# A change to a kernel

A Trainium2 kernel in raw Bass. Each change is traced through the code before it is run; then its result is given, and at the end why.

## The inputs

From the reference program:

~~~python
D_MODEL = 1024
BATCH = 1
SEQ = 512
DEPTH = 1
GRID_W = 64
WIN_H_MAX = 8
WIN_W = 16
ATTN_HEADS = 8
ATTN_HEAD_DIM = 64
ATTN_WIDTH = ATTN_HEADS * ATTN_HEAD_DIM
DN_HEADS = 4
DN_HEAD_DIM = 128
DN_WIDTH = DN_HEADS * DN_HEAD_DIM
DN_CONV = 5
DN_CHUNK = 64
D_MIX = ATTN_WIDTH + DN_WIDTH
IN_COLS = 3 * ATTN_WIDTH + 4 * DN_WIDTH + 4 * DN_HEADS
N_GROUPS = 8
EXPERTS_PER_GROUP = 8
N_EXPERTS = N_GROUPS * EXPERTS_PER_GROUP
TOP_K_IN_GROUP = 2
D_EXPERT = D_MODEL // 4
MOE_BLOCK = 256
EPS = 1e-6
ML_HEADS = 4
ML_HEAD_DIM = 256
ML_W = ML_HEADS * ML_HEAD_DIM
ML_CHUNK = 64
SC_W = D_MODEL
CONV_K = 3
SB_HEADS = 16
SB_HEAD_DIM = 64
SB_W = SB_HEADS * SB_HEAD_DIM
SB_BLOCK = 128
N_BRANCH = 3
D_FF = 4 * D_MODEL
SPLIT_SIZES = (ML_W, ML_W, ML_W, ML_W, ML_HEADS, ML_HEADS,
               SC_W, SC_W, SC_W,
               SB_W, SB_W, SB_W,
               D_MODEL, D_MODEL, D_MODEL)
N_IN = sum(SPLIT_SIZES)
_drawn_inputs = setup_inputs
def setup_inputs(seed=0):
    out = dict(first_inputs(seed))
    for name, value in second_inputs(seed + 1).items():
        if name != "x":
            out[name + "_2"] = value
    return out
def setup_inputs(seed=0):
    import zlib
    import numpy as np
    out = dict(_drawn_inputs(seed))
    spreads = {}
    factors = {'ln1_g': 2.751,
     'attn_q_norm_g': 3.846,
     'attn_k_norm_g': 4.367,
     'attn_out_norm_g': 11.996,
     'dn_out_norm_g': 5.118,
     'ln2_g': 3.954,
     'router_group_b': 6.877,
     'router_expert_b': 4.398,
     'ml_norm_g_2': 149.328,
     'norm_mlp_g_2': 10.296,
     'norm_final_g_2': 23.435,
     'conv_w_2': 2.881,
     'w_sc_proj_2': 2.892,
     'w_sb_proj_2': 4.328}
    for name, (base, spread) in spreads.items():
        noise = np.random.default_rng([zlib.crc32(name.encode()), seed]).standard_normal(out[name].shape)
        drawn = base * np.exp(spread * noise) if base else spread * noise
        out[name] = __import__('jax').numpy.asarray(drawn.astype(out[name].dtype))
    for name, factor in factors.items():
        out[name] = (out[name] * factor).astype(out[name].dtype)
    return out
~~~

## The kernel

This version passes the check below. Parts that the changes do not touch are left out, as marked.

~~~python
from contextlib import contextmanager
import numpy as np
import concourse.bass as bass
from concourse import mybir
F32 = mybir.dt.float32
F32R = mybir.dt.float32r
I32 = mybir.dt.int32
U32 = mybir.dt.uint32
ALU = mybir.AluOpType
ACT = mybir.ActivationFunctionType
X_AXIS = mybir.AxisListType.X
P = 128
T = 512
TT = T // P
D = 1024
KT = D // P
EPS = 1e-6
HA, DA = 8, 64
GW, GH = 64, T // 64
WIN = 16
KROWS = 2 * GH - 2
HD, DD = 4, 128
CONV = 5
NG, EG = 8, 8
NE = NG * EG
DE = 256
SLOTS = 2 * T
BLK = 64
HM, DM = 4, 256
HS, DS = 16, 64
DFF = 4 * D
UNIT = 2048
UC = UNIT // KT
RAW = 4
SPLIT = 2
BIG = 1e30
# ... lines 37 to 43 stand in the diff
ROWS = {}
_n = 0
for _name, _w in (("a_log", 8), ("dt_bias", 8), ("rb", NG + NE), ("b_if", 8)):
    ROWS[_name] = _n
# ... lines 48 to 53 stand in the diff
         "ones": p >= 0 * f}
    return np.stack([m[k].astype(np.float32) for k in CONSTS], axis=1)
def build(nc, x_in, cols_in, rows_in, consts_in, bias_in, w_in, w_ab, w_out, w_router, w_gate, w_up, w_down,
          w_in2, w_gates2, w_ml, w_sc, w_sb, w_out2, w_up2, w_down2, gfin_in, out, upto=None, blk=BLK):
    stages = []
    BANK = 24
    holders = {}
    for i in range(3 * BANK):
        h = nc.alloc_semaphore(f"local{i}")
# ... lines 63 to 66 left out
    def local(name):
        k = len(stages)
        i = used.get(k, 0)
        used[k] = i + 1
        num = banks[k % 3][i]
        if num in holders:
            nc.release_semaphore(holders[num])
        holders[num] = nc.alloc_semaphore(name, num=num)
        return holders[num]
    def sem(name):
        return nc.alloc_semaphore(name)
# ... lines 78 to 86 left out
    o_w = o_p + 4608
    end = 229344
    KB = 1024
    def at(name, offset, shape, dt=F32):
        size = int(np.prod(shape[1:])) * 4
        assert offset % 32 == 0 and offset + size <= end, (name, offset, size, end)
        return nc.alloc_sbuf_tensor_at(name, shape, dt, offset=offset)
# ... lines 94 to 100 left out
    cols = at("cols", o_cols, [P, NCOLS])
    rows = at("rows", o_rows, [P, NROWS])
    assert o_rows + 4 * NROWS <= o_w
    act_hi = at("act_hi", o_a, [P, KT, T], F32R)
    act_lo = at("act_lo", o_a + 16 * KB, [P, KT, T], F32R)
    PS = nc.alloc_psum_tensor("PS", [P, 8, 512], F32)
    const = {n: consts[:, i, :] for i, n in enumerate(CONSTS)}
    ident, ones = const["ident"], const["ones"]
    def col(name, j=0):
        return cols[:, COLS[name] + j:COLS[name] + j + 1]
    def row(name, n):
# ... lines 112 to 114 left out
    raw_full = [sem(f"raw_full{i}") for i in range(RAW)]
    hi_ready, lo_ready = sem("hi_ready"), sem("lo_ready")
    pe_unit = sem("pe_unit")
    evac = {n: sem(f"{n}_evac") for n in ("act", "dve")}
    done = {n: sem(f"{n}_stage") for n in ("pe", "act", "dve", "pool")}
    steps = {n: sem(f"{n}_steps") for n in ("act", "dve", "pool")}
    passed = {n: sem(f"{n}_passed") for n in ("sp", "pe", "pool")}
    def pass_wait(eng, name):
        eng.sem_inc(passed[name], 1)
    s_load = sem("s_load")
    s_small = sem("s_small")
    small_uses = []
    s_out = sem("s_out")
    class Steps:
        def __init__(self, eng, name):
            self.eng, self.sem, self.n = eng, steps[name], 0
        def __call__(self, ins):
            ins.then_inc(self.sem, 1)
            self.n += 1
            return self.n
        def wait(self, n=None):
            self.eng.wait_ge(self.sem, self.n if n is None else n)
# ... lines 137 to 139 left out
    class Stream:
        n = 0
        left = {"act": 0, "dve": 0}
    def raw_slot(u):
        return u % RAW
    def load_unit(sp, u, u_reg, view, src):
# ... lines 146 to 151 left out
        dst = raw[:, raw_slot(u), :]
        if view:
            dst = dst.rearrange(view[0], **view[1])
        sp.dma_start(dst, src).then_inc(raw_full[raw_slot(u)], 16)
# ... lines 156 to 163 left out
    def split_hi(act, u, u_reg, uses, wide=False):
# ... lines 165 to 173 left out
        nc.scalar.activation(parts(u, wide)[0], raw[:, raw_slot(u), :], ACT.Copy).then_inc(hi_ready, 1)
# ... lines 175 to 182 left out
    def add_stage(**parts):
        if group:
            group[-1].append(parts)
        else:
            stages.append(parts)
# ... lines 188 to 196 left out
    def dense(tag, sources, mode, out_fn, by, acc_hi=act_hi, acc_lo=act_lo, loaded=0, lent=None, act_also=None, dve_also=None, pool_part=None):
# ... lines 198 to 263 left out
        def pe_part(pe):
# ... lines 265 to 267 left out
        def taker(eng, st, j):
            if half_of[j] is None:
                eng.wait_ge(pe_unit, u0 + j + 1)
                out_fn(eng, st, j, psum_of(j)).then_inc(evac[bys[j]], 1)
            elif half_of[j] == 1:
                eng.wait_ge(s_mid, mids[j])
                out_fn(eng, st, j, psum_of(j, 0), slice(0, 2)).then_inc(evac[bys[j]], 1)
                eng.wait_ge(pe_unit, u0 + j + 1)
                out_fn(eng, st, j, psum_of(j, 1), slice(2, 4)).then_inc(evac[bys[j]], 1)
# ... lines 277 to 284 left out
        def dve_part(dve, st):
            for j in range(n):
                u = u0 + j
                if bys[j] == "dve":
                    taker(dve, st, j)
                split_lo(dve, u + 2, u + 2)
                if dve_also:
                    dve_also(dve, st, j, counts[j])
        add_stage(sp=sp_part, pe=pe_part, act=act_part, dve=dve_part, **({"pool": pool_part} if pool_part else {}))
    def halves(w, c0, n):
# ... lines 295 to 301 stand in the diff
                for tt in range(TT):
                    last = nc.tensor.transpose(PS[:, bank + c % 8, tt * P:(tt + 1) * P], src_tile(tt, c), ident)
                last.then_inc(s_t, 1)
        s_h = local(f"{tag}_h")
        def act_part(act, st):
            for c in range(n_c):
# ... lines 308 to 314 stand in the diff
            for c in range(n_c):
                dve.wait_ge(s_h, c + 1)
                g = gain(c) if gain else 1.0
                nc.vector.scalar_tensor_tensor(dst_lo[:, c, :], PS[:, bank + c % 8, :], g, dst_hi[:, c, :].bitcast(F32),
                                               ALU.mult, ALU.subtract)
        add_stage(pe=pe_part, act=act_part, dve=dve_part)
    def normalise(tag, src, dst, ss, inv, width, scratch, eps_scale=None, extra=1.0):
        groups = src.shape[1]
        eps_scale = width if eps_scale is None else eps_scale
        s_sq, s_var, s_std = local(f"{tag}_sq"), local(f"{tag}_var"), local(f"{tag}_std")
        few = groups == TT and width == D
        chunks = 4
        gc = groups // chunks
        sc = scratch.rearrange("p (g w) -> p g w", w=width)
        def act_part(act, st):
            for i in range(chunks):
                if few:
                    if i < 2:
                        nc.scalar.activation(sc[:, i, :], src[:, i, :], ACT.Square, accum_out=ss[:, i:i + 1]).then_inc(s_sq, 1)
                else:
                    nc.scalar.activation(sc[:, i * gc:(i + 1) * gc, :], src[:, i * gc:(i + 1) * gc, :], ACT.Square).then_inc(s_sq, 1)
            act.wait_ge(s_var, 1)
            nc.scalar.activation(inv, ss, ACT.Sqrt).then_inc(s_std, 1)
        def dve_part(dve, st):
# ... lines 339 to 343 left out
            else:
                for i in range(chunks):
# ... lines 346 to 348 left out
            nc.vector.tensor_scalar(ss, ss, 1.0 / eps_scale, EPS, ALU.mult, ALU.add).then_inc(s_var, 1)
            dve.wait_ge(s_std, 1)
            st.then(nc.vector.reciprocal(inv, inv))
            if extra != 1.0:
                st.then(nc.vector.tensor_scalar(inv, inv, extra, None, ALU.mult))
            if few:
                for i in range(groups):
                    nc.vector.tensor_scalar(dst[:, i, :], src[:, i, :], inv[:, i:i + 1], None, ALU.mult)
            else:
# ... lines 358 to 365 stand in the diff
    def first_sp(sp):
        for tt in range(TT):
            sp.dma_start(x[:, tt, :], xv[:, tt, :]).then_inc(s_load, 16)
        sp.dma_start(consts[:, :, :], consts_in).then_inc(s_load, 16)
        sp.dma_start(cols[:, :], cols_in).then_inc(s_load, 16)
        sp.dma_start(rows[:, :], rows_in).then_inc(s_load, 16)
    s_bias = sem("s_bias")
# ... lines 373 to 379 stand in the diff
            split_hi(act, u, u, 1)
    def first_dve(dve, st):
# ... lines 382 to 387 stand in the diff
    q_tok = at("q_tok", o_b, [P, TT, 512])
    k_tok = at("k_tok", o_b + 8 * KB, [P, TT, 512])
    v_tok = at("v_tok", o_b + 16 * KB, [P, TT, 512])
    qT = at("qT", o_b + 24 * KB, [P, 4, T])
    kT = at("kT", o_w, [P, 4, T])
    mix = at("mix", o_m, [P, KT, T])
    sq_a = at("sq_a", o_m, [P, 2, TT * 512])
    stat_q = at("stat_q", o_w + 36 * KB, [P, 4, 32])
# ... lines 396 to 410 stand in the diff
        prob = at("prob", o_b + 8 * KB, [P, DEEP, 512])
        probT = at("probT", o_m, [P, DEEP, TT, P])
        o_tok = at("o_tok", o_b, [P, TT, 512])
        mx = at("mx", o_w + 40 * KB, [P, 32])
# ... lines 415 to 455 stand in the diff
            values(N - 2)
            values(N - 1)
        def act_part(act, st):
            def copy(u):
# ... lines 460 to 471 stand in the diff
                exponentials(u + 1)
                if u:
                    copy(u - 2)
                    copy(u - 1)
            copy(N - 2)
            copy(N - 1)
        def dve_part(dve, st):
            def head_out(h):
                dve.wait_ge(s_exp, TT * (h + 1))
                st.then(nc.vector.reciprocal(rinv[:, TT * h:TT * (h + 1)], rsum[:, TT * h:TT * (h + 1)]))
                dve.wait_ge(s_av, TT * (h + 1))
                nc.vector.tensor_tensor(o_tok[:, :, h * DA:(h + 1) * DA],
                                        PS[:, 6 + h % 2, 0:TT * DA].rearrange("p (t e) -> p t e", e=DA),
                                        rinv[:, TT * h:TT * (h + 1)].rearrange("p (t e) -> p t e", e=1).broadcast_to([P, TT, DA]),
                                        ALU.mult).then_inc(s_o, 1)
            dve.wait_ge(s_bias, 16)
            for u in range(N):
                h, i = divmod(u, TT)
# ... lines 490 to 505 stand in the diff
    sq_o = at("sq_o", o_b + 16 * KB, [P, TT * 512])
    ab_w = at("ab_w", o_b + 25 * KB, [P, KT, 16])
    def load_small(tag, w_dram, w_f32):
        small_uses.append(tag)
        add_stage(pool=lambda pool, st: pool.dma_start(w_f32[:, :, :], w_dram).then_inc(s_small, 16))
# ... lines 511 to 517 stand in the diff
    ab_wl = at("ab_wl", o_b + 26 * KB, [P, KT, 16], F32R)
    o_s = o_w + 36 * KB
    ab = at("ab", o_s, [P, TT, 16])
    def small_product(tag, w_f32, w_hi, w_lo, w_rows, n, dst):
        landed = (small_uses.index(tag) + 1) * 16
        s_wh, s_wl, s_p, s_r = local(f"{tag}_wh"), local(f"{tag}_wl"), local(f"{tag}_p"), local(f"{tag}_r")
        def act_part(act, st):
            act.wait_ge(s_small, landed)
            nc.scalar.activation(w_hi[:, :, :], w_f32[:, :, :], ACT.Copy).then_inc(s_wh, 1)
        def dve_part(dve, st):
# ... lines 528 to 532 left out
            nc.vector.tensor_copy(dst, PS[:, 6, 0:TT * n].rearrange("p (t n) -> p t n", n=n))
        def pe_part(pe):
# ... lines 535 to 543 left out
        add_stage(act=act_part, dve=dve_part, pe=pe_part)
    ab_rows = at("ab_rows", o_b + 27 * KB, [P, T])
    small_product("ab", ab_w, ab_wh, ab_wl, ab_rows, 16, ab[:, :, :])
    def dn_out_fn(eng, st, j, ps, ms=None):
# ... lines 548 to 566 left out
    def conv_stage():
        s_pads, s_c, s_g0, s_g1 = local("pads"), local("cv_c"), local("cv_g0"), local("cv_g1")
        def pool_part(pool, st):
            nc.gpsimd.memset(conv_in[:, :, 0:2], 0.0)
            nc.gpsimd.memset(conv_in[:, :, T + 2:T + 4], 0.0).then_inc(s_pads, 1)
        def convolve(dve, st, j):
            tiles = (2 * j, 2 * j + 1)
            for i in tiles:
                st(nc.vector.tensor_scalar(conv_o[:, i, :], conv_in[:, i, 0:T], col("conv", i * CONV), None, ALU.mult))
            for w in range(1, CONV):
                for i in tiles:
                    st.wait(st.n - 1 if w < CONV - 1 or i == tiles[0] else st.n)
                    last = nc.vector.scalar_tensor_tensor(conv_o[:, i, :], conv_in[:, i, w:w + T], col("conv", i * CONV + w),
                                                          conv_o[:, i, :], ALU.mult, ALU.add)
# ... lines 581 to 584 left out
        def dve_also(dve, st, j, left):
# ... lines 586 to 590 left out
            elif j <= 6:
                dve.wait_ge(evac["act"], left - 1)
# ... lines 593 to 598 left out
        def act_also(act, st, j, left):
            if j == 0:
                act.wait_ge(s_g0, 2)
                nc.scalar.activation(rates[:, :], row("a_log", 8), ACT.Exp).then_inc(s_g1, 1)
                nc.scalar.activation(t_c[:, :, :], t_b[:, :, :], ACT.Exp, scale=-1.0).then_inc(s_g1, 1)
                nc.scalar.activation(b_log[:, :, :], b_abs[:, :, :], ACT.Exp, scale=-1.0).then_inc(s_g1, 1)
                act.wait_ge(s_g1, 3)
                nc.scalar.activation(t_c[:, :, :], t_c[:, :, :], ACT.Ln, bias=1.0).then_inc(s_g1, 1)
                nc.scalar.activation(b_log[:, :, :], b_log[:, :, :], ACT.Ln, bias=1.0).then_inc(s_g1, 1)
# ... lines 608 to 618 left out
    def to_tokens():
        s_t, s_c = local("dt_t"), local("dt_c")
        def pe_part(pe):
# ... lines 622 to 629 left out
        def act_part(act, st):
            for u in range(3 * TT):
                act.wait_ge(s_t, u + 1)
                dst = (dq_tok, dk_tok, dv_tok)[u // TT]
                nc.scalar.activation(dst[:, u % TT, :], PS[:, u % 8, :], ACT.Copy).then_inc(s_c, 1)
        def pool_part(pool, st):
            for i, (n, m) in enumerate((("gt", -FAR), ("lt", -FAR), ("le", FAR), ("ge", FAR))):
                nc.gpsimd.tensor_scalar(far[:, i, :], const[n], m, -m, ALU.mult, ALU.add)
            nc.gpsimd.tensor_scalar(off16[:, :], const["diag16"], -1.0, 1.0, ALU.mult, ALU.add)
        add_stage(pe=pe_part, act=act_part, pool=pool_part)
# ... lines 640 to 659 left out
    def grams():
        s_g, s_gk = local("gr_g"), local("gr_gk")
        def pe_part(pe):
            for b, (rhs) in enumerate((dkT, dqT)):
                for h in range(HD):
                    for tt in range(TT):
# ... lines 666 to 668 left out
                        bank = (4 * b + h) % 6
# ... lines 670 to 679 left out
        def dve_part(dve, st):
# ... lines 681 to 688 left out
        add_stage(pe=pe_part, act=act_part, dve=dve_part)
# ... lines 690 to 707 left out
    def beta_exp():
        s_e = local("be_e")
        def act_part(act, st):
            nc.scalar.activation(t_a[:, :, :], gc[:, :, :], ACT.Exp).then_inc(s_e, 1)
        def dve_part(dve, st):
            dve.wait_ge(s_e, 1)
            nc.vector.tensor_tensor(bexp[:, :, :], t_a[:, :, :], beta[:, :, :], ALU.mult)
        add_stage(act=act_part, dve=dve_part)
    beta_exp()
    def delta():
# ... lines 718 to 811 left out
        def pe_part(pe):
# ... lines 813 to 829 left out
        def take(eng, who, a, s, hb):
# ... lines 831 to 835 left out
            for dst, how, b in mine:
                ps = PS[:, 3 * hb + b, :]
                out = flat(dst, hb)
                if who == "act":
                    nc.scalar.activation(out, ps, ACT.Copy).then_inc(s_ea, 1)
# ... lines 841 to 844 left out
                else:
                    nc.vector.scalar_tensor_tensor(dst[:, hb, :, :], ps.rearrange("p (a b) -> p a b", b=P), -1.0,
                                                   middle(ident, TT), ALU.mult, ALU.add).then_inc(s_ev, 1)
# ... lines 848 to 854 left out
        def act_decay(act, a, hb):
            act.wait_ge(s_dr, 2 * a.b + hb + 1)
            for tt in range(TT):
                last = nc.scalar.activation(a.lo_m[:, hb, tt, :], a.lo_m[:, hb, tt, :], ACT.Exp, scale=-1.0,
                                            bias=lnb[:, tt, a.dh[hb]:a.dh[hb] + 1])
            last.then_inc(s_de, 1)
        def act_query(act, a, hb):
            act.wait_ge(s_qr, 2 * a.b + hb + 1)
            nc.scalar.activation(flat(a.qkT, hb), flat(a.qkT, hb), ACT.Exp)
            nc.scalar.activation(flat(a.qeT, hb), PS[:, 6 + hb, :], ACT.Exp).then_inc(s_qe, 1)
        def act_last(act, a):
# ... lines 866 to 868 left out
            nc.scalar.activation(kdsc[:, e, :], kdsc[:, e, :], ACT.Exp).then_inc(s_kx, 1)
# ... lines 870 to 935 left out
        def dve_state(dve, a, n):
# ... lines 937 to 939 left out
            for hb in range(2):
# ... lines 941 to 947 left out
                dst = dn_o[:, tt, h * DD:(h + 1) * DD]
                if a.d == 0:
                    nc.vector.tensor_copy(dst, PS[:, 6 + hb, P:2 * P]).then_inc(s_oo, 1)
                else:
                    nc.vector.tensor_tensor(dst, dst, PS[:, 6 + hb, P:2 * P], ALU.add).then_inc(s_oo, 1)
        def dve_part(dve, st):
# ... lines 954 to 983 left out
        def pool_part(pool, st):
            for a in batches:
                for hb, h in enumerate(a.heads):
                    pool.wait_ge(s_qe, 2 * a.b + hb + 1)
                    nc.gpsimd.tensor_tensor(flat(a.qeT, hb), flat(a.qeT, hb), dqT[:, h, :], ALU.mult)
                    nc.gpsimd.tensor_tensor(flat(a.qkT, hb), flat(a.qkT, hb), KQ[:, h, :], ALU.mult).then_inc(s_qq, 1)
        add_stage(pool=pool_part, pe=pe_part, act=act_part, dve=dve_part)
# ... lines 991 to 996 left out
    def gate_z():
# ... lines 998 to 1000 left out
        def dve_part(dve, st):
            dve.wait_ge(s_z, 1)
            nc.vector.tensor_tensor(dn_n[:, :, :], dn_n[:, :, :], dn_z[:, :, :], ALU.mult)
        add_stage(act=act_part, dve=dve_part)
# ... lines 1005 to 1007 left out
    def split_into(tag, src, hi, lo):
        s_h = local(f"{tag}_h")
        def act_part(act, st):
            for c in range(0, KT, 2):
                nc.scalar.activation(hi[:, c:c + 2, :], src[:, c:c + 2, :], ACT.Copy).then_inc(s_h, 1)
        def dve_part(dve, st):
            for c in range(0, KT, 2):
                dve.wait_ge(s_h, c // 2 + 1)
                nc.vector.tensor_tensor(lo[:, c:c + 2, :], src[:, c:c + 2, :], hi[:, c:c + 2, :].bitcast(F32), ALU.subtract)
        add_stage(act=act_part, dve=dve_part)
# ... lines 1018 to 1037 left out
    KOV = SLOTS // blk
# ... lines 1039 to 1042 left out
    table = at("table", o_b + 15 * KB, [P, KOV, NE])
# ... lines 1044 to 1054 left out
    def route():
# ... lines 1056 to 1062 left out
        def pool_part(pool, st):
            nc.gpsimd.iota(iota[:, :], pattern=[[1, SLOTS]], base=0, channel_multiplier=0,
                           allow_small_or_imprecise_dtypes=True).then_inc(s_i, 1)
        def act_part(act, st):
            act.wait_ge(s_e0, 1)
            nc.scalar.activation(eg, tmp8, ACT.Exp).then_inc(s_e1, 1)
            act.wait_ge(s_e0, 2)
            nc.scalar.activation(e21, den, ACT.Exp).then_inc(s_e1, 1)
        def dve_part(dve, st):
# ... lines 1072 to 1123 left out
            kk = iota[:, 0:KOV].rearrange("p (k e) -> p k e", e=1).broadcast_to([P, KOV, NE])
# ... lines 1125 to 1135 left out
        def pe_part(pe):
# ... lines 1137 to 1145 left out
        add_stage(pool=pool_part, act=act_part, dve=dve_part, pe=pe_part)
# ... lines 1147 to 1152 left out
    def select():
        s_h, s_first = local("sl_h"), local("sl_first")
        def act_part(act, st):
            for tt in range(TT):
                nc.scalar.activation(tok_hi[:, tt, :], xn2[:, tt, :], ACT.Copy).then_inc(s_h, 1)
        def dve_part(dve, st):
            for tt in range(TT):
                dve.wait_ge(s_h, tt + 1)
# ... lines 1161 to 1167 left out
        def pool_part(pool, st):
            for tt in range(TT - 1):
                nc.gpsimd.tensor_scalar(sel_t[:, tt, :], iota[:, :], dest[:, 0, tt:tt + 1], None, ALU.is_equal).then_inc(s_first, 1)
        add_stage(act=act_part, dve=dve_part, pool=pool_part)
    select()
    def sort_tokens():
        s_b, s_e = local("so_b"), local("so_e")
        def pool_part(pool, st):
            nc.gpsimd.memset(sorted_h[:, :, SLOTS:SLOTS + blk], 0.0)
        def pe_part(pe):
# ... lines 1178 to 1186 left out
        def act_part(act, st):
            for u in range(2 * KT):
                c, half = divmod(u, 2)
                act.wait_ge(s_b, u + 1)
                nc.scalar.activation(sorted_h[:, c, half * 512:(half + 1) * 512], PS[:, u % 8, :], ACT.Copy,
                                     scale=col("ln2_i", c)).then_inc(s_e, 1)
        add_stage(pool=pool_part, pe=pe_part, act=act_part)
# ... lines 1194 to 1205 left out
    def experts():
# ... lines 1207 to 1238 left out
        last = At(NE // BODY, 0)
# ... lines 1240 to 1270 left out
        def pool_part(pool, st):
            nc.gpsimd.memset(st_hi[:, :, :, blk:P].bitcast(F32), 0.0)
            nc.gpsimd.memset(st_lo[:, :, :, blk:P].bitcast(F32), 0.0).then_inc(s_z, 1)
            def body(a):
                if a.had(2):
                    pool.wait_ge(pe_unit, a.e * 3 + (u0 - 5) if not a.first or a.e > 2 else u0 + 2)
                b = a.p % 2
                n = pool.value_load(start_i[0:1, bass.ds(a.e, 1)], min_val=0, max_val=SLOTS)
                src = sorted_h[:, :, bass.ds(n, blk)]
                nc.gpsimd.tensor_copy(st_hi[:, b, :, 0:blk], src).then_inc(s_cp, 1)
                pool.wait_ge(s_cp, a.e + 1)
                pass_wait(pool, "pool")
                nc.gpsimd.tensor_tensor(st_lo[:, b, :, 0:blk], src, st_hi[:, b, :, 0:blk].bitcast(F32), ALU.subtract).then_inc(s_stat, 1)
            each(pool, body)
# ... lines 1285 to 1305 left out
        def pe_part(pe):
# ... lines 1307 to 1338 left out
        def y_out(eng, a, half, s_y):
# ... lines 1340 to 1344 left out
            src, dst = PS[0:blk, 3 + 2 * b + half, :], y_sb[0:blk, slot, c]
# ... lines 1346 to 1369 left out
        def dve_part(dve, st):
# ... lines 1371 to 1388 left out
        add_stage(sp=sp_part, pool=pool_part, pe=pe_part, act=act_part, dve=dve_part)
# ... lines 1390 to 1396 left out
    def extra_blocks():
# ... lines 1398 to 1427 left out
        def pool_part(pool, st):
            def body(k):
                pool.wait_ge(s_gu, k + 1)
                n = pool.value_load(over_i[0:1, 1, bass.ds(k, 1)], min_val=0, max_val=SLOTS)
                nc.gpsimd.tensor_copy(ov_st[:, :, :], sorted_h[:, :, bass.ds(n, blk)]).then_inc(s_st, 1)
            each(pool, body)
        def pe_part(pe):
# ... lines 1435 to 1456 left out
        def act_part(act, st):
            def body(k):
# ... lines 1459 to 1461 left out
                nc.scalar.activation(ov_hT[:, :, 0:blk], PS[:, 2, 0:2 * blk].rearrange("p (j n) -> p j n", j=2), ACT.Copy).then_inc(s_ht, 1)
            each(act, body)
        def dve_part(dve, st):
# ... lines 1465 to 1472 left out
        add_stage(sp=sp_part, pool=pool_part, pe=pe_part, act=act_part, dve=dve_part)
# ... lines 1474 to 1476 left out
    def combine():
        s_gather, s_go = [sem(f"cb_g{tt}") for tt in range(TT)], sem("cb_go")
        def sp_part(sp):
            sp.drain().then_inc(s_go, 1)
        def pool_part(pool, st):
            for i in range(4):
                pool.wait_ge(y_store[i], NE // 4 * 16)
            pool.wait_ge(s_go, 1)
            for tt in range(TT):
                for k in range(2):
                    pool.indirect_dma_start(y_rows[:, k, tt, :], None, y_sorted[0:SLOTS, :],
                                            bass.IndirectOffsetOnAxis(ap=dest_u[:, k, tt:tt + 1], axis=0)).then_inc(s_gather[tt], 16)
        def dve_part(dve, st):
# ... lines 1490 to 1494 left out
        add_stage(sp=sp_part, pool=pool_part, dve=dve_part)
# ... lines 1496 to 1502 left out
    def hidden(tag, gain, also=lambda: None):
# ... lines 1504 to 1531 left out
    def ml_out(eng, st, j, ps, ms=None):
# ... lines 1533 to 1547 left out
    def ml_rows():
        s_a, s_e, s_l, s_t, s_r, s_b, s_f = (local("mr_" + n) for n in ("a", "e", "l", "t", "r", "b", "f"))
        def pool_part(pool, st):
            nc.gpsimd.memset(v_aug[:, :, :, DM:VA], 1.0)
        def dve_part(dve, st):
# ... lines 1553 to 1574 left out
        def act_part(act, st):
            act.wait_ge(s_a, 1)
            nc.scalar.activation(lt[:, :, :], lt[:, :, :], ACT.Exp, scale=-1.0).then_inc(s_e, 1)
            act.wait_ge(s_e, 1)
            nc.scalar.activation(lt[:, :, :], lt[:, :, :], ACT.Ln, bias=1.0).then_inc(s_e, 1)
            act.wait_ge(s_b, 2)
            for h in range(HM):
                nc.scalar.activation(Rb[:, h, :], PS[:, 2 + h, :], ACT.Copy).then_inc(s_f, 1)
# ... lines 1583 to 1585 left out
        def pe_part(pe):
# ... lines 1587 to 1599 left out
        add_stage(pool=pool_part, dve=dve_part, act=act_part, pe=pe_part)
    ml_rows()
    def ml_keys():
        s_t, s_c = local("mk_t"), local("mk_c")
        def pe_part(pe):
# ... lines 1605 to 1611 left out
        def act_part(act, st):
            for u in range(TT * HM):
                tt, h = divmod(u, HM)
                act.wait_ge(s_t, u + 1)
                nc.scalar.activation(kw[:, tt, h * DM:(h + 1) * DM], PS[:, u % 7, 0:DM], ACT.Copy, scale=wst[:, tt, h:h + 1]).then_inc(s_c, 1)
        add_stage(pe=pe_part, act=act_part)
# ... lines 1618 to 1623 left out
    def ml_pair(pair):
# ... lines 1625 to 1627 left out
        def pe_part(pe):
# ... lines 1629 to 1653 left out
        def act_part(act, st):
            for hb, h in enumerate(heads):
# ... lines 1656 to 1659 left out
                nc.scalar.activation(flat(sT, hb), flat(sT, hb), ACT.Exp, scale=-1.0).then_inc(s_ex, 1)
        def dve_part(dve, st):
# ... lines 1662 to 1695 left out
        add_stage(pe=pe_part, act=act_part, dve=dve_part)
# ... lines 1697 to 1711 left out
    def merge_with(sig, first, split=False):
# ... lines 1713 to 1731 left out
    def branches():
# ... lines 1733 to 1744 left out
                st(V.tensor_scalar(sc_c[:, c, :], sc_z[:, c, 0:T], col("conv2", 3 * c), None, ALU.mult))
# ... lines 1746 to 1748 left out
                    st(V.scalar_tensor_tensor(sc_c[:, c, :], sc_z[:, c, w:w + T], col("conv2", 3 * c + w), sc_c[:, c, :], ALU.mult, ALU.add))
# ... lines 1750 to 1753 left out
        def copy_to(dst, scale=1.0):
# ... lines 1755 to 1769 left out
        dense("branches", sources, modes, lambda eng, st, j, ps, *ms: fns[j](eng, st, js[j], ps, *ms), bys, his, los,
              pool_part=lambda pool, st: nc.gpsimd.memset(sc_z[:, :, 0:2], 0.0).then_inc(s_pad, 1))
# ... lines 1772 to 1782 left out
    def stick():
# ... lines 1784 to 1791 left out
        def pe_part(pe):
# ... lines 1793 to 1833 left out
        def act_part(act, st):
            def copy(h):
# ... lines 1836 to 1838 left out
                nc.scalar.activation(z_of(h)[:, T:NZ], zps[:, T:NZ], ACT.Copy).then_inc(s_zc, 1)
            def logs(h):
                act.wait_ge(s_ab, h + 1)
                nc.scalar.activation(l_of(h), l_of(h), ACT.Exp, scale=-1.0).then_inc(s_e, 1)
                act.wait_ge(s_e, h + 1)
                nc.scalar.activation(l_of(h), l_of(h), ACT.Ln, bias=1.0).then_inc(s_ln, 1)
            def weights(h):
                act.wait_ge(s_arg, h + 1)
                nc.scalar.activation(z_of(h), z_of(h), ACT.Exp).then_inc(s_A, 1)
            def out_y(h):
                act.wait_ge(s_av, h + 1)
                nc.scalar.activation(by_tok[:, :, h * DS:(h + 1) * DS], PS[:, 6 + h % 2, 0:TT * DS].rearrange("p (t e) -> p t e", e=DS),
                                     ACT.Copy).then_inc(s_y, 1)
# ... lines 1852 to 1866 left out
        def dve_part(dve, st):
# ... lines 1868 to 1894 left out
        add_stage(pe=pe_part, act=act_part, dve=dve_part)
# ... lines 1896 to 1902 left out
    def mlp():
# ... lines 1904 to 1921 left out
        def sp_part(sp):
            def body(c):
                for j in range(8):
                    s, u, _ = num(c, j)
                    if j < 4:
                        src = w_up2[:, bass.ds(c * D + j * UC, UC)].rearrange("(c p) n -> p c n", p=P)
                    else:
                        p, hf = divmod(j - 4, 2)
                        src = w_down2[bass.ds(c * D + hf * 512, 512), p * 512:(p + 1) * 512].rearrange("(c p) n -> p c n", p=P)
                    load_unit(sp, s, u, ("p (c n) -> p c n", dict(c=KT if j < 4 else KT // 2)), src)
            each(sp, body)
        def pe_part(pe):
# ... lines 1934 to 1988 left out
        def dve_part(dve, st):
# ... lines 1990 to 2011 left out
        add_stage(sp=sp_part, pe=pe_part, act=act_part, dve=dve_part)
# ... lines 2013 to 2015 left out
    s_gf = sem("gfin")
    normalise("nf", x[:, :, :], xn3[:, :, :], stat3[:, 0, :], stat3[:, 1, :], D, sq3[:, :])
    add_stage(pool=lambda pool, st: pool.dma_start(gfin[:, :], gfin_in).then_inc(s_gf, 16))
    s_fin = sem("fin")
# ... lines 2020 to 2022 left out
        for tt in range(TT):
            nc.vector.tensor_tensor(xn3[:, tt, :], xn3[:, tt, :], gfin[:, :], ALU.mult).then_inc(s_fin, 1)
    def final_sp(sp):
        for tt in range(TT):
# ... lines 2027 to 2029 left out
    add_stage(dve=final_dve, sp=final_sp)
    return_stages = stages if upto is None else stages[:upto]
    def close(eng, name, k):
        eng.drain().then_inc(done[name], 1)
# ... lines 2034 to 2073 left out
def lay_out(a):
    f = np.float32
    def by_partition(v, n):
        return np.asarray(v, f).reshape(n, P).T
    def by_rows(w):
        return w.reshape(KT, P, -1).transpose(1, 0, 2).copy()
    c = np.zeros((P, NCOLS), f)
    def put(name, block):
        c[:, COLS[name]:COLS[name] + block.shape[1]] = block
    put("ln1", by_partition(a["ln1_g"][0], KT))
    put("qg", np.concatenate([a["attn_q_norm_g"][0]] * 2)[:, None])
    put("kg", np.concatenate([a["attn_k_norm_g"][0]] * 2)[:, None])
    put("attn_out", by_partition(a["attn_out_norm_g"][0], 4))
    put("dn_out", np.asarray(a["dn_out_norm_g"][0])[:, None])
    put("ln2", by_partition(a["ln2_g"][0], KT))
    put("ln2_i", np.asarray(a["ln2_g"][0]).reshape(P, KT))
# ... lines 2090 to 2109 stand in the diff
        "x": np.asarray(a["x"]), "cols": c, "rows": np.broadcast_to(r, (P, NROWS)).copy(), "consts": constant_matrices(),
        "bias": bias, "w_in": w_in, "w_ab": by_rows(w_in[:, -16:]), "w_out": np.asarray(a["w_out"][0]),
        "w_router": by_rows(np.concatenate([np.asarray(a["router_group_w"][0]), np.asarray(a["router_expert_w"][0])], axis=1)),
        "w_gate": np.asarray(a["expert_w_gate"][0]), "w_up": np.asarray(a["expert_w_up"][0]), "w_down": np.asarray(a["expert_w_down"][0]),
        "w_in2": w_in2, "w_gates2": by_rows(w_in2[:, g0:g0 + 2 * HM]),
        "w_ml": np.asarray(a["w_ml_proj_2"][0]), "w_sc": np.asarray(a["w_sc_proj_2"][0]), "w_sb": np.asarray(a["w_sb_proj_2"][0]),
        "w_out2": np.asarray(a["w_out_2"][0]), "w_up2": np.asarray(a["w_up_2"][0]), "w_down2": np.asarray(a["w_down_2"][0]),
        "gfin": np.broadcast_to(np.asarray(a["norm_final_g_2"]), (P, D)).copy(),
    }
def kernel(**inputs):
# ... lines 2120 to 2123 left out
    args = [nc.dram_tensor(f"in_{n}", v.shape, F32, kind="ExternalInput").ap() for n, v in arrays.items()]
    args.append(nc.dram_tensor("out_y", (1, T, D), F32, kind="ExternalOutput").ap())
# ... lines 2126 to 2128 left out
~~~

## The check

Each version is built for the chip and then run in the instruction-level simulator with its race detector on. The run must end, and the outputs must be finite and agree with the reference within bounds. A version can fail by a data race, a semaphore race, a deadlock, NaN or inf, wrong values, a read of memory that it has not written, or a refusal by the build. The simulator fills memory that was never written with NaN and refuses most reads of bytes that still belong to an earlier tile.

## Change 1, to the kernel above

~~~diff
--- before.py
+++ after.py
@@ -37,7 +37,7 @@
 COLS = {}
 _n = 0
 for _name, _w in (("ln1", KT), ("qg", 1), ("kg", 1), ("attn_out", 4), ("dn_out", 1), ("ln2", KT), ("ln2_i", KT),
-                  ("mix2", KT), ("ml", KT), ("mlp2", KT), ("conv", 12 * CONV), ("conv2", KT * 3)):
+                  ("mix2", KT), ("ml", KT), ("mlp2", KT), ("conv", 12 * CONV), ("conv2", KT * 3), ("token", TT)):
     COLS[_name] = _n
     _n += _w
 NCOLS = _n
@@ -48,6 +48,8 @@
     _n += _w
 NROWS = _n
 CONSTS = ("ident", "le", "ge", "lt", "gt", "diag16", "ones")
+KEY_FROM, KEY_N = (0, 1, 3, 5), (3, 4, 4, 3)
+BIAS_OF, BIAS_AT = (0, 1, 1, 2), (0, 192, 448, 640)
 def constant_matrices():
     p, f = np.arange(P)[:, None], np.arange(P)[None, :]
     m = {"ident": p == f, "le": p <= f, "ge": p >= f, "lt": p < f, "gt": p > f, "diag16": p // 16 == f // 16,
@@ -295,7 +297,7 @@
         return [w[r * 512:(r + 1) * 512, c0 + 512 * p:c0 + 512 * (p + 1)] for p in range(n // 2) for r in range(2)]
     def slabs(w, c0, n):
         return [w[:, c0 + UC * j:c0 + UC * (j + 1)] for j in range(n)]
-    def transposes(tag, src_tile, gain, n_c=KT, dst_hi=act_hi, dst_lo=act_lo, dst_f32=None, bank=0):
+    def transposes(tag, src_tile, gain, n_c=KT, dst_hi=act_hi, dst_lo=act_lo, dst_f32=None, bank=0, placed=None):
         s_t = local(f"{tag}_t")
         def pe_part(pe):
             for c in range(n_c):
@@ -308,7 +310,10 @@
                 act.wait_ge(s_t, c + 1)
                 dst = dst_f32[:, c, :] if dst_f32 is not None else dst_hi[:, c, :]
                 g = gain(c) if gain else 1.0
-                nc.scalar.activation(dst, PS[:, bank + c % 8, :], ACT.Copy, scale=g).then_inc(s_h, 1)
+                src = PS[:, bank + c % 8, :]
+                if placed:
+                    dst, src = placed(dst), src.rearrange("p (b r c) -> p b r c", r=GH, c=8)
+                nc.scalar.activation(dst, src, ACT.Copy, scale=g).then_inc(s_h, 1)
         def dve_part(dve, st):
             if dst_f32 is not None:
                 return
@@ -358,8 +363,9 @@
                 nc.vector.tensor_tensor(dst, src, inv.rearrange("p (g w) -> p g w", w=1).broadcast_to([P, groups, width]), ALU.mult)
         add_stage(act=act_part, dve=dve_part)
     xv = x_in.rearrange("o (t p) d -> p (o t) d", p=P)
-    attn_bias = at("attn_bias", o_w + 8 * KB, [P, HA, KROWS, GW])
+    attn_bias = at("attn_bias", o_w + 8 * KB, [P, HA, BIAS_AT[-1]])
     xn = at("xn", o_b, [P, TT, D])
+    token_u = at("token_u", o_w + 40 * KB + 512, [P, TT], U32)
     sq_b = at("sq_b", o_m, [P, TT * D])
     stat_a = at("stat_a", o_w, [P, 32])
     stat_b = at("stat_b", o_w + 128, [P, 32])
@@ -373,7 +379,7 @@
     def first_pool(pool, st):
         pool.wait_ge(s_load, 7 * 16)
     def load_bias(pool, st):
-        pool.dma_start(attn_bias[:, :, :, :], bias_in).then_inc(s_bias, 16)
+        pool.dma_start(attn_bias[:, :, :], bias_in).then_inc(s_bias, 16)
     def first_act(act, st):
         act.wait_ge(s_load, 7 * 16)
         for u in range(SPLIT):
@@ -382,6 +388,7 @@
         dve.wait_ge(s_load, 7 * 16)
         for u in range(SPLIT):
             split_lo(dve, u, u)
+        nc.vector.tensor_copy(token_u[:, :], cols[:, COLS["token"]:COLS["token"] + TT])
     add_stage(sp=first_sp, act=first_act, dve=first_dve, pe=lambda pe: pe.wait_ge(s_load, 7 * 16), pool=first_pool)
     normalise("n1", x[:, :, :], xn[:, :, :], stat_a[:, 0:TT], stat_b[:, 0:TT], D, sq_b[:, :])
     transposes("t1", lambda tt, c: xn[:, tt, c * P:(c + 1) * P], lambda c: col("ln1", c))
@@ -396,15 +403,28 @@
     qkv = [q_tok, k_tok, v_tok]
     def qkv_out(eng, st, j, ps, ms):
         return nc.scalar.activation(qkv[j // 2][:, ms, :], ps, ACT.Copy)
+    def by_block(row):
+        return row.rearrange("p (r b c) -> p b r c", r=GH, c=8)
     dense("qkv", halves(w_in, 0, 6), "token", qkv_out, "act", pool_part=load_bias)
+    qkv_left = Stream.left["act"]
+    v_rows = nc.dram_tensor("v_rows", [T, HA * DA], F32).ap()
+    s_v = [sem("v_out"), sem("v_in")]
+    def v_out(sp):
+        sp.wait_ge(evac["act"], qkv_left)
+        sp.dma_start(v_rows.rearrange("(t p) d -> p t d", p=P), v_tok[:, :, :]).then_inc(s_v[0], 16)
+    def v_in(pool, st):
+        pool.wait_ge(s_v[0], 16)
+        for i in range(TT):
+            pool.indirect_dma_start(v_tok[:, i, :], None, v_rows, bass.IndirectOffsetOnAxis(ap=token_u[:, i:i + 1], axis=0)).then_inc(s_v[1], 16)
     def heads64(t):
         return t[:, :, :].rearrange("p t (h e) -> p (t h) e", e=DA)
     with together():
+        add_stage(sp=v_out, pool=v_in)
         normalise("nq", heads64(q_tok), heads64(q_tok), stat_q[:, 0, :], stat_q[:, 1, :], DA, sq_a[:, 0, :], extra=DA ** -0.5)
         normalise("nk", heads64(k_tok), heads64(k_tok), stat_q[:, 2, :], stat_q[:, 3, :], DA, sq_a[:, 1, :])
     with together():
-        transposes("tq", lambda tt, c: q_tok[:, tt, c * P:(c + 1) * P], lambda c: col("qg"), n_c=4, dst_f32=qT)
-        transposes("tk", lambda tt, c: k_tok[:, tt, c * P:(c + 1) * P], lambda c: col("kg"), n_c=4, dst_f32=kT, bank=4)
+        transposes("tq", lambda tt, c: q_tok[:, tt, c * P:(c + 1) * P], lambda c: col("qg"), n_c=4, dst_f32=qT, placed=by_block)
+        transposes("tk", lambda tt, c: k_tok[:, tt, c * P:(c + 1) * P], lambda c: col("kg"), n_c=4, dst_f32=kT, placed=by_block, bank=4)
     def attention():
         DEEP = 4
         logit = at("logit", o_m + 8 * KB, [P, DEEP, 512])
@@ -415,41 +435,59 @@
         nmx = at("nmx", o_w + 40 * KB + 128, [P, 32])
         rsum = at("rsum", o_w + 40 * KB + 256, [P, 32])
         rinv = at("rinv", o_w + 40 * KB + 384, [P, 32])
+        s_zero = local("a_zero")
         s_logit, s_max, s_exp = local("a_logit"), local("a_max"), local("a_exp")
         s_pt, s_pts, s_av, s_o = local("a_pt"), local("a_pts"), local("a_av"), local("a_o")
         N = HA * TT
+        def keys(i):
+            return slice(64 * KEY_FROM[i], 64 * (KEY_FROM[i] + KEY_N[i]))
+        def offset(i):
+            return 64 * KEY_FROM[i] % P
+        def chunks(i):
+            return range(64 * KEY_FROM[i] // P, -(-64 * (KEY_FROM[i] + KEY_N[i]) // P))
+        def pool_part(pool, st):
+            for i in range(TT):
+                if offset(i):
+                    nc.gpsimd.memset(prob[:, i, 0:offset(i)], 0.0)
+                end = offset(i) + 64 * KEY_N[i]
+                if end % P:
+                    nc.gpsimd.memset(prob[:, i, end:end + 64], 0.0)
+            pool.drain().then_inc(s_zero, 1)
         def pe_part(pe):
             def logits(u):
                 h, i = divmod(u, TT)
                 if u >= DEEP:
                     pe.wait_ge(s_max, u - DEEP + 1)
                 r = slice((h % 2) * DA, (h % 2) * DA + DA)
-                nc.tensor.matmul(PS[:, u % DEEP, :], qT[r, h // 2, i * P:(i + 1) * P], kT[r, h // 2, :],
+                nc.tensor.matmul(PS[:, u % DEEP, 0:64 * KEY_N[i]], qT[r, h // 2, i * P:(i + 1) * P], kT[r, h // 2, keys(i)],
                                  start=True, stop=True).then_inc(s_logit, 1)
             def turn(u):
                 pe.wait_ge(s_exp, u + 1)
                 if u >= 2:
                     pe.wait_ge(s_pts, u - 1)
-                for kt in range(TT):
-                    last = nc.tensor.transpose(PS[:, 4 + u % 2, kt * P:(kt + 1) * P], prob[:, u % DEEP, kt * P:(kt + 1) * P], ident)
+                for k in range(len(chunks(u % TT))):
+                    last = nc.tensor.transpose(PS[:, 4 + u % 2, k * P:(k + 1) * P], prob[:, u % DEEP, k * P:(k + 1) * P], ident)
                 last.then_inc(s_pt, 1)
             def values(u):
                 h, i = divmod(u, TT)
                 pe.wait_ge(s_pts, u + 1)
                 if i == 0 and h >= 2:
                     pe.wait_ge(s_o, h - 1)
-                for kt in range(TT):
-                    last = nc.tensor.matmul(PS[:, 6 + h % 2, i * DA:(i + 1) * DA], probT[:, u % DEEP, kt, :],
-                                            v_tok[:, kt, h * DA:(h + 1) * DA], start=(kt == 0), stop=(kt == TT - 1))
+                ks = chunks(i)
+                for k, kt in enumerate(ks):
+                    last = nc.tensor.matmul(PS[:, 6 + h % 2, i * DA:(i + 1) * DA], probT[:, u % DEEP, k, :],
+                                            v_tok[:, kt, h * DA:(h + 1) * DA], start=(k == 0), stop=(k == len(ks) - 1))
                 last.then_inc(s_av, 1)
-            logits(0)
-            logits(1)
+            for u in range(DEEP):
+                logits(u)
+            pe.wait_ge(s_zero, 1)
+            pe.wait_ge(s_v[1], TT * 16)
             for u in range(0, N, 2):
-                if u + 2 < N:
-                    logits(u + 2)
-                    logits(u + 3)
                 turn(u)
                 turn(u + 1)
+                if u + DEEP < N:
+                    logits(u + DEEP)
+                    logits(u + DEEP + 1)
                 if u:
                     values(u - 2)
                     values(u - 1)
@@ -460,12 +498,15 @@
                 act.wait_ge(s_pt, u + 1)
                 if u >= DEEP:
                     act.wait_ge(s_av, u - DEEP + 1)
-                nc.scalar.activation(probT[:, u % DEEP, :, :].rearrange("p a b -> p (a b)"), PS[:, 4 + u % 2, :], ACT.Copy).then_inc(s_pts, 1)
+                n = len(chunks(u % TT))
+                nc.scalar.activation(probT[:, u % DEEP, 0:n, :].rearrange("p a b -> p (a b)"), PS[:, 4 + u % 2, 0:n * P], ACT.Copy).then_inc(s_pts, 1)
             def exponentials(u):
                 act.wait_ge(s_max, u + 1)
                 if u >= DEEP:
                     act.wait_ge(s_pt, u - DEEP + 1)
-                nc.scalar.activation(prob[:, u % DEEP, :], logit[:, u % DEEP, :], ACT.Exp, bias=nmx[:, u:u + 1],
+                i = u % TT
+                n = 64 * KEY_N[i]
+                nc.scalar.activation(prob[:, i, offset(i):offset(i) + n], logit[:, u % DEEP, 0:n], ACT.Exp, bias=nmx[:, u:u + 1],
                                      accum_out=rsum[:, u:u + 1]).then_inc(s_exp, 1)
             for u in range(0, N, 2):
                 exponentials(u)
@@ -490,16 +531,16 @@
                 dve.wait_ge(s_logit, u + 1)
                 if u >= DEEP:
                     dve.wait_ge(s_exp, u - DEEP + 1)
-                k0 = KROWS // 2 - 1 - 2 * i
+                n = 64 * KEY_N[i]
                 st.then(nc.vector.tensor_tensor_reduce(
-                    out=logit[:, u % DEEP, :], in0=PS[:, u % DEEP, :],
-                    in1=attn_bias[:, h, k0:k0 + GH, :].rearrange("p r c -> p (r c)"),
+                    out=logit[:, u % DEEP, 0:n], in0=PS[:, u % DEEP, 0:n],
+                    in1=attn_bias[:, h, BIAS_AT[BIAS_OF[i]]:BIAS_AT[BIAS_OF[i]] + n],
                     scale=1.0, scalar=-3e38, op0=ALU.add, op1=ALU.max, accum_out=mx[:, u:u + 1]))
                 nc.vector.tensor_scalar(nmx[:, u:u + 1], mx[:, u:u + 1], -1.0, None, ALU.mult).then_inc(s_max, 1)
                 if u % TT == 3 and u >= 7:
                     head_out((u - 7) // TT)
             head_out(HA - 1)
-        add_stage(pe=pe_part, act=act_part, dve=dve_part)
+        add_stage(pe=pe_part, act=act_part, dve=dve_part, pool=pool_part)
         return o_tok
     o_tok = attention()
     attn_n = at("attn_n", o_b + 8 * KB, [P, TT, 512])
@@ -511,7 +552,7 @@
     with together():
         load_small("ab", w_ab, ab_w)
         normalise("nao", o_tok[:, :, :], attn_n[:, :, :], stat_q[:, 0, 0:TT], stat_q[:, 1, 0:TT], 512, sq_o[:, :])
-    transposes("tao", lambda tt, c: attn_n[:, tt, c * P:(c + 1) * P], lambda c: col("attn_out", c), n_c=4, dst_f32=mix)
+    transposes("tao", lambda tt, c: attn_n[:, tt, c * P:(c + 1) * P], lambda c: col("attn_out", c), n_c=4, dst_f32=mix, placed=by_block)
     conv_in = at("conv_in", o_b, [P, 12, T + CONV - 1])
     z_tok = at("z_tok", o_w, [P, TT, 512])
     ab_wh = at("ab_wh", o_b + 25 * KB + 512, [P, KT, 16], F32R)
@@ -2090,20 +2131,26 @@
     put("mix2", by_partition(a["norm_mix_g_2"][0], KT))
     put("ml", by_partition(a["ml_norm_g_2"][0], KT))
     put("mlp2", by_partition(a["norm_mlp_g_2"][0], KT))
+    block, place = np.divmod(np.arange(T), 64)
+    put("token", by_partition(place // 8 * GW + block * 8 + place % 8, TT))
     put("conv", np.asarray(a["dn_conv_w"][0]).reshape(CONV, 12, P).transpose(2, 1, 0).reshape(P, 12 * CONV))
     put("conv2", np.asarray(a["conv_w_2"][0]).reshape(3, KT, P).transpose(2, 1, 0).reshape(P, 3 * KT))
     r = np.concatenate([np.asarray(a["dn_a_log"]).reshape(-1), np.asarray(a["dn_dt_bias"]).reshape(-1),
                         np.asarray(a["router_group_b"]).reshape(-1), np.asarray(a["router_expert_b"]).reshape(-1),
                         np.asarray(a["b_if_2"]).reshape(-1)]).astype(f)
     rpb = np.asarray(a["attn_rpb"][0])
-    r2, qc = np.divmod(np.arange(P), GW)
-    kk, kc = np.arange(KROWS), np.arange(GW)
-    first = np.clip(qc - WIN // 2, 0, GW - WIN)
-    inside = (kc[None] >= first[:, None]) & (kc[None] < first[:, None] + WIN)
-    ro = kk[None] + 1 - r2[:, None]
-    co = np.clip(kc[None] - qc[:, None] + WIN - 1, 0, 2 * WIN - 2)
-    table = rpb[:, ro[:, :, None], co[:, None, :]].transpose(1, 0, 2, 3)
-    bias = np.where(inside[:, None, None, :], table, f(-BIG)).astype(f)
+    bias = np.empty((P, HA, BIAS_AT[-1]), f)
+    row, c8 = np.divmod(np.arange(64), 8)
+    for i in (0, 1, 3):
+        qc = np.concatenate([8 * (2 * i + b) + c8 for b in range(2)])
+        kc = np.concatenate([8 * (KEY_FROM[i] + b) + c8 for b in range(KEY_N[i])])
+        qr, kr = np.tile(row, 2), np.tile(row, KEY_N[i])
+        first = np.clip(qc - WIN // 2, 0, GW - WIN)
+        inside = (kc[None] >= first[:, None]) & (kc[None] < first[:, None] + WIN)
+        ro = kr[None] - qr[:, None] + GH - 1
+        co = np.clip(kc[None] - qc[:, None] + WIN - 1, 0, 2 * WIN - 2)
+        at = BIAS_AT[BIAS_OF[i]]
+        bias[:, :, at:at + len(kc)] = np.where(inside[:, None, :], rpb[:, ro, co].transpose(1, 0, 2), f(-BIG))
     w_in, w_in2 = np.asarray(a["w_in"][0]), np.asarray(a["w_in_2"][0])
     g0 = 4 * D
     return {
~~~

### Trace

1. Hunks in order.
- `COLS` gains `token` (4 columns). `KEY_FROM`, `KEY_N`, `BIAS_OF` and `BIAS_AT` are new.
- `transposes` takes `placed`, a permuted destination and PSUM source.
- `attn_bias` becomes [P,8,640]. `token_u` is new at o_w+40K+512, and `first_dve` writes it.
- `v_out` on SP stores `v_tok` to `v_rows`. `v_in` on Pool gathers it back, with semaphores `s_v[0]` and `s_v[1]`.
- `tq`, `tk` and `tao` use `by_block`.
- Attention works on 192 or 256 keys, zeroes the pads of `prob` on Pool (`a_zero`), and moves `logits` after `turn`.
- The host builds `token` and the bias.

2. Space. The old column count is 8+1+1+4+1+8+8+8+8+8+60+24 = 139, or 556 bytes. The new one is 143, or 572. Both lie below 576, and `at` requires offsets in multiples of 32, so a `rows` tensor that cleared 556 clears 572 too. `attn_bias` takes 8*640*4 = 20 KiB, from o_w+8K to o_w+28K. `rinv` ends at o_w+40K+512, exactly where `token_u` begins. No overlap appears in the printed lines.

3. Is the permutation in `tq` the right direction? `placed` views the destination as (r b c) and the source as (b r c), so dst[r*64+b*8+c] = src[b*64+r*8+c]. For a token-order source, the source's outer digit is the grid row and the middle one is the column block, so the destination is block*64+row*8+c. That is block order, because both digits run over 8. For `tao` the same map takes block order back to tokens. The `token` values place//8*64+block*8+place%8 gather V in the same block order. All three agree.

4. Window cover. Tile 0 has query columns 0..15 and needs keys 0..22: blocks 0..2. Tile 1 needs 8..38: blocks 1..4. Tile 2 needs 24..54: blocks 3..6. Tile 3 needs 40..63: blocks 5..7. `KEY_FROM` and `KEY_N` match. Tiles 1 and 2 share a bias: neither clips, and both keys start 8 columns before the queries. The old row index 6-2i+kr+1-r2 equals kr-qr+7, the new `ro`. Bias offsets 0, 192, 192, 448 with widths 192, 256, 256, 192 end at 640.

5. Chunks and pads. The offsets are 0, 64, 64, 64. Data ends at 192, 320, 320, 256, so the pads behind it are 192:256, 320:384, 320:384 and none. Chunks are {0,1}, {0,1,2}, {1,2,3}, {2,3}. Every transposed column is either exponential output or zeroed. `prob` slot i equals u % DEEP since TT = DEEP = 4, so the pads survive all heads. PE waits `s_zero` before the first `turn`.

6. PE order in attention. `logits(0..3)` come first. At u=0, after `turn(0)` and `turn(1)`, `logits(4)` waits `s_max` >= 1 and bank 0 is free. At u=14, `logits(18)` waits 15. At u=28 `logits` has stopped with 31. `turn(u)` needs `s_exp` u+1, whose logits were issued earlier. No cycle here.

7. V round trip data order. The store waits for the evacuations, `v_in` waits `s_v[0]` >= 16, and PE waits `s_v[1]` >= 64, the sum of four gathers. The Trainium skill's page "DMA: Bandwidth & Descriptors" says the full increment means that the data has landed, and only the full total is awaited. The data order is closed.

8. SP queue. Can the new `sp.wait_ge(evac["act"], qkv_left)` hold up anything that ACT needs first? The weight units are also issued by SP with `load_unit`. `halves(w_in, 0, 6)` gives 6 sources, units 0..5. `first_act` splits units 0 and 1, although `first_sp` loads only x, consts, cols and rows, so those units come from the qkv stage's `sp_part`. SP must therefore run ahead of the stages.

9. How far ahead do the splits reach? `dve_part` prints `split_lo(dve, u + 2, u + 2)` for every j. With u0 = 0: j=0 splits unit 2, j=3 splits unit 5, j=4 splits unit 6, j=5 splits unit 7. Units 6 and 7 are not among the six sources; they belong to the next `dense`, whose SP part is in a later stage. `act_part` of `dense` is left out; its splits must feed those low halves, which subtract the high half, so unit 6 is due around j=4 in the ACT loop.

10. The trip by hand, before the change: SP issues 0..5, passes stages without SP parts, then issues 6 and 7 into slots 2 and 3 once units 2 and 3 are split. ACT at j=4 finds unit 6 coming. After the change: SP issues 0..5 and reaches `v_out`, in the stage right after qkv. It stands at `evac["act"] >= qkv_left`. `qkv_left` is taken after the whole qkv `dense`, so it includes the final evacuation at j=5, which needs `pe_unit` u0+6.

11. ACT in that state: in iteration 4 it reaches `split_hi` of unit 6 and needs `raw_full[2]` for the second load of slot 2. Whether the split stands before or after `taker` within an iteration makes no difference, as iteration 5's `taker` follows iteration 4's split. ACT is the only taker (`"act"`), so the last `evac["act"]` cannot arrive. SP waits for ACT, and ACT waits for a load behind SP's wait.

12. Could units 6 and 7 be loaded earlier? `loaded` in `dense` allows a part already loaded elsewhere, but qkv has only its own six sources and `v_out` comes directly after it. Another in-between SP part, in `combine`, is a plain `sp.drain()` that waits on no engine. The merging code of `together` is left out; nothing printed moves later loads ahead of `v_out`.

13. Remaining: `token_u` is copied from fp32 to U32 on DVE, small exact integers. The 4-D activation views are [P,8,8,8] on both sides. The bias DMA shapes agree.

14. Weighing. Indexing, bias, pads and attention waits hold. The fault met first is the SP wait in `v_out`, which holds back unit 6 while ACT needs that unit before its last qkv evacuation. It holds on every schedule, given that ACT's split loop keeps the two-ahead distance that DVE's printed loop has. The forecast is a deadlock.

Verdict before the run: it deadlocks (chance of passing: 22 in 100).

### Result

The version deadlocked.

~~~text
DeadlockException: Deadlock detected!
simulate(): machine quiescent with 10 timeline(s) still parked — deadlock:
  Core 0: ACT waits for SP, SP waits for ACT.
  The program has branches, so an instruction said to be still to come may never run.
  Core 0: ACT is stuck at I-10660 (Activation, kernel.py:176): raw_full2 (Sem174) is 16 and must be >= 32. SP I-260 (DMACopy, kernel.py:157) would add 16, but comes 1 instruction after I-258, where SP is stuck; 34 more instructions would add to it.
  Core 0: SP is stuck at I-258 (DMACopy, kernel.py:414): act_evac (Sem179) is 4 and must be >= 6. ACT I-10662 (Activation, kernel.py:405) would add 1, but comes 1 instruction after I-10660, where ACT is stuck; 53 more instructions would add to it.
  Core 0: PE is stuck at I-1378 (EventSemaphore, just before kernel.py:305): act_stage (Sem182) is 3 and must be >= 4. ACT I-10668 (Drain, just before kernel.py:340) would add 1, but comes 5 instructions after I-10660, where ACT is stuck; 49 more instructions would add to it.
  Core 0: DVE is stuck at I-12851 (TensorTensor, kernel.py:182): hi_ready (Sem176) is 6 and must be >= 7. ACT I-10660 (Activation, kernel.py:176) would add 1, but 
~~~

## Trying a fix

Steps 10 and 11 found this: SP is stuck in `v_out` with `act_evac` at 4 of 6, while ACT needs `raw_full2` at 32, which SP adds next. The store needs a queue without weight loads; Pool already waits for it in `v_in`.

~~~diff
--- before.py
+++ after.py
@@ -410,8 +410,7 @@
     v_rows = nc.dram_tensor("v_rows", [T, HA * DA], F32).ap()
     s_v = [sem("v_out"), sem("v_in")]
-    def v_out(sp):
-        sp.wait_ge(evac["act"], qkv_left)
-        sp.dma_start(v_rows.rearrange("(t p) d -> p t d", p=P), v_tok[:, :, :]).then_inc(s_v[0], 16)
     def v_in(pool, st):
+        pool.wait_ge(evac["act"], qkv_left)
+        pool.dma_start(v_rows.rearrange("(t p) d -> p t d", p=P), v_tok[:, :, :]).then_inc(s_v[0], 16)
         pool.wait_ge(s_v[0], 16)
         for i in range(TT):
@@ -420,5 +419,5 @@
         return t[:, :, :].rearrange("p t (h e) -> p (t h) e", e=DA)
     with together():
-        add_stage(sp=v_out, pool=v_in)
+        add_stage(pool=v_in)
         normalise("nq", heads64(q_tok), heads64(q_tok), stat_q[:, 0, :], stat_q[:, 1, :], DA, sq_a[:, 0, :], extra=DA ** -0.5)
         normalise("nk", heads64(k_tok), heads64(k_tok), stat_q[:, 2, :], stat_q[:, 3, :], DA, sq_a[:, 1, :])
~~~

SP can load unit 6 freely, so ACT reaches its last qkv evacuation and Pool's wait for 6 ends. Store, gathers and PE's wait for 64 keep their order. No space or count changes. Pool blocks nothing ACT needs before that evacuation in the printed lines. The remaining risk is a fault in attention or the left-out stage gates that the deadlock hid, so a pass is likely but not certain. Chance of passing: 85 in 100.

The patched version passed the check.

The run confirms that the cycle is gone and that no second fault showed behind it in the simulator; the patched version was not run on a chip. The patch cures the fault: Pool waits for `evac["act"]` itself, so the store is still ordered after the evacuations. It gives up only the store's place on SP's queue. Pool's queue is not without weight loads, as the try puts it: `load_small` issues the load of `w_ab` there, behind the store. That does no harm, because ACT waits for that load in `small_product`, after its last qkv evacuation. ACT, which makes these evacuations, could issue the store instead, after the last of them and behind a wait for its own count; that was not run.

## Why change 1 failed

A wait on an in-order queue holds every load behind it. The rule comes from the code and the message. A chip would hang too (not run), since the Trainium skill's page "DMA: Bandwidth & Descriptors" puts a DMA's semaphore wait on the issuing sequencer before dispatch. Before the change, no printed SP part between the qkv loads and the next weight loads waited for ACT's last evacuation.

The trace in hindsight. Steps 8 to 11 decided it, and they hold.

Step 11 rested on ACT's left-out split loop, inferred from DVE's printed `split_lo(dve, u + 2, u + 2)`. The result settles that doubt: ACT stands at a split, and the evacuations still missing come after it. Step 12 left the merging code of `together` open; the result shows that no later load was moved ahead of `v_out`. The patched version keeps the permutation, bias, pads and attention waits of steps 3 to 6, and it passed with them.

To carry over. When a wait is added to a queue that also prefetches for later stages, check how far the engine it waits for already reads into those later loads. Here ACT splits two units ahead, past the end of its own stage, so a wait on SP for ACT's last evacuation holds back the load that ACT needs to get there.
